# Semaphore numbering moved to start at one: seeding of the producer/consumer, slot and phase semaphores, and the matching wait levels

A Trainium2 kernel in raw Bass, reviewed for correctness before it was run.

## The reference

~~~python
import jax, jax.numpy as jnp
from jax import lax
import numpy as np
D_MODEL = 1024
BATCH = 1
SEQ = 1024
DEPTH = 2
HEAD_DIM = 64
N_MLSTM_HEADS = D_MODEL // (2 * HEAD_DIM)
N_SB_HEADS = D_MODEL // (2 * HEAD_DIM)
D_MLSTM = N_MLSTM_HEADS * HEAD_DIM
D_SB = N_SB_HEADS * HEAD_DIM
D_MIX = D_MLSTM + D_SB
D_FF = 4 * D_MODEL
CONV_WIDTH = 4
MLSTM_CHUNK = 64
SB_BLOCK = 128
NORM_EPS = 1e-6
D_IN_PROJ = 4 * D_MLSTM + 2 * N_MLSTM_HEADS + 3 * D_SB
kernel_name = "hymba_mlstm_stickbreaking_trunk"
def _rmsnorm(x, g):
    xf = x.astype(jnp.float32)
    y = xf * lax.rsqrt(jnp.mean(xf * xf, axis=-1, keepdims=True) + NORM_EPS)
    return y * g.astype(jnp.float32)
def _head_rmsnorm(y, g):
    B, S, H, d = y.shape
    return _rmsnorm(y, g.reshape(H, d))
def _causal_depthwise_conv(u, w, b):
    S = u.shape[1]
    up = jnp.pad(u, ((0, 0), (CONV_WIDTH - 1, 0), (0, 0)))
    y = b
    for j in range(CONV_WIDTH):
        y = y + up[:, j:j + S, :] * w[j]
    return y
def _to_heads(a, H):
    B, S, _ = a.shape
    return a.reshape(B, S, H, HEAD_DIM).transpose(0, 2, 1, 3).astype(jnp.float32)
def _mlstm_chunkwise(q, k, v, i_pre, f_pre):
    B, H, S, d = q.shape
    L = MLSTM_CHUNK
    nc = S // L
    q = q * (d ** -0.5)
    logf = jax.nn.log_sigmoid(f_pre)
    def to_chunks(a):
        return jnp.moveaxis(a.reshape(B, H, nc, L, *a.shape[3:]), 2, 0)
    tri = jnp.tril(jnp.ones((L, L), dtype=bool))
    def step(carry, inp):
        C, n, m_prev = carry
        qc, kc, vc, ic, fc = inp
        b = jnp.cumsum(fc, axis=-1)
        Dlog = jnp.where(tri, b[..., :, None] - b[..., None, :] + ic[..., None, :], -jnp.inf)
        m_inter = b + m_prev[..., None]
        m = jnp.maximum(m_inter, jnp.max(Dlog, axis=-1))
        W = jnp.exp(Dlog - m[..., None]) * jnp.einsum('bhtd,bhsd->bhts', qc, kc)
        s_inter = jnp.exp(m_inter - m)
        num = s_inter[..., None] * jnp.einsum('bhtk,bhkv->bhtv', qc, C) + jnp.einsum('bhts,bhsv->bhtv', W, vc)
        den = s_inter * jnp.einsum('bhtk,bhk->bht', qc, n) + jnp.sum(W, axis=-1)
        h = num / jnp.maximum(jnp.abs(den), jnp.exp(-m))[..., None]
        b_last = b[..., -1]
        g = b_last[..., None] - b + ic
        m_new = jnp.maximum(b_last + m_prev, jnp.max(g, axis=-1))
        decay = jnp.exp(b_last + m_prev - m_new)
        w_s = jnp.exp(g - m_new[..., None])
        C_new = decay[..., None, None] * C + jnp.einsum('bhs,bhsk,bhsv->bhkv', w_s, kc, vc)
        n_new = decay[..., None] * n + jnp.einsum('bhs,bhsk->bhk', w_s, kc)
        return (C_new, n_new, m_new), h
    init = (jnp.zeros((B, H, d, d), jnp.float32), jnp.zeros((B, H, d), jnp.float32),
            jnp.zeros((B, H), jnp.float32))
    _, hs = lax.scan(step, init, (to_chunks(q), to_chunks(k), to_chunks(v), to_chunks(i_pre), to_chunks(logf)))
    return jnp.moveaxis(hs, 0, 2).reshape(B, H, S, d)
def _stick_breaking(q, k, v):
    B, H, S, d = q.shape
    scale = d ** -0.5
    outs = []
    for blk in range(S // SB_BLOCK):
        t0 = blk * SB_BLOCK
        t1 = t0 + SB_BLOCK
        qb = q[:, :, t0:t1]
        kb = k[:, :, :t1]
        vb = v[:, :, :t1]
        z = jnp.einsum('bhtd,bhsd->bhts', qb, kb) * scale
        causal = jnp.arange(t1)[None, :] < (t0 + jnp.arange(SB_BLOCK))[:, None]
        log_1m_beta = jnp.where(causal, jax.nn.log_sigmoid(-z), 0.0)
        after = lax.cumsum(log_1m_beta, axis=3, reverse=True) - log_1m_beta
        A = jnp.where(causal, jnp.exp(jax.nn.log_sigmoid(z) + after), 0.0)
        outs.append(jnp.einsum('bhts,bhsv->bhtv', A, vb))
    return jnp.concatenate(outs, axis=2)
def setup_inputs(seed: int = 0) -> dict:
    key = jax.random.key(seed)
    ks = jax.random.split(key, 15)
    f32 = jnp.float32
    x = jax.random.normal(ks[0], (BATCH, SEQ, D_MODEL), f32)
    attn_norm_g = 1.0 + 0.02 * jax.random.normal(ks[1], (DEPTH, D_MODEL), f32)
    w_in = jax.random.normal(ks[2], (DEPTH, D_MODEL, D_IN_PROJ), f32) * D_MODEL ** -0.5
    conv_w = jax.random.normal(ks[3], (DEPTH, CONV_WIDTH, 2 * D_MLSTM), f32) * CONV_WIDTH ** -0.5
    conv_b = 0.02 * jax.random.normal(ks[4], (DEPTH, 2 * D_MLSTM), f32)
    b_igate = 0.1 * jax.random.normal(ks[5], (DEPTH, N_MLSTM_HEADS), f32)
    b_fgate = jnp.linspace(3.0, 6.0, N_MLSTM_HEADS, dtype=f32)[None, :] + 0.1 * jax.random.normal(ks[6], (DEPTH, N_MLSTM_HEADS), f32)
    q_norm_g = 1.0 + 0.02 * jax.random.normal(ks[7], (DEPTH, HEAD_DIM), f32)
    k_norm_g = 1.0 + 0.02 * jax.random.normal(ks[8], (DEPTH, HEAD_DIM), f32)
    out_norm_g = 1.0 + 0.02 * jax.random.normal(ks[9], (DEPTH, D_MIX), f32)
    w_out = jax.random.normal(ks[10], (DEPTH, D_MIX, D_MODEL), f32) * D_MIX ** -0.5
    mlp_norm_g = 1.0 + 0.02 * jax.random.normal(ks[11], (DEPTH, D_MODEL), f32)
    w_up = jax.random.normal(ks[12], (DEPTH, D_MODEL, D_FF), f32) * D_MODEL ** -0.5
    w_down = jax.random.normal(ks[13], (DEPTH, D_FF, D_MODEL), f32) * D_FF ** -0.5
    return {"x": x, "attn_norm_g": attn_norm_g, "w_in": w_in, "conv_w": conv_w, "conv_b": conv_b,
            "b_igate": b_igate, "b_fgate": b_fgate, "q_norm_g": q_norm_g, "k_norm_g": k_norm_g,
            "out_norm_g": out_norm_g, "w_out": w_out, "mlp_norm_g": mlp_norm_g, "w_up": w_up, "w_down": w_down}
def reference(x, attn_norm_g, w_in, conv_w, conv_b, b_igate, b_fgate, q_norm_g, k_norm_g,
              out_norm_g, w_out, mlp_norm_g, w_up, w_down):
    B, S, _ = x.shape
    o_qk, o_v, o_o, o_i, o_f = 0, 2 * D_MLSTM, 3 * D_MLSTM, 4 * D_MLSTM, 4 * D_MLSTM + N_MLSTM_HEADS
    o_sb = 4 * D_MLSTM + 2 * N_MLSTM_HEADS
    for l in range(DEPTH):
        h = _rmsnorm(x, attn_norm_g[l]).astype(x.dtype)
        p = h @ w_in[l]
        qk_m = jax.nn.silu(_causal_depthwise_conv(p[..., o_qk:o_v], conv_w[l], conv_b[l]))
        q_m = _to_heads(qk_m[..., :D_MLSTM], N_MLSTM_HEADS)
        k_m = _to_heads(qk_m[..., D_MLSTM:], N_MLSTM_HEADS)
        v_m = _to_heads(p[..., o_v:o_o], N_MLSTM_HEADS)
        o_gate = jax.nn.sigmoid(p[..., o_o:o_i].astype(jnp.float32))
        i_pre = (p[..., o_i:o_f] + b_igate[l]).astype(jnp.float32).transpose(0, 2, 1)
        f_pre = (p[..., o_f:o_sb] + b_fgate[l]).astype(jnp.float32).transpose(0, 2, 1)
        y_m = _mlstm_chunkwise(q_m, k_m, v_m, i_pre, f_pre).transpose(0, 2, 1, 3)
        y_m = _head_rmsnorm(y_m, out_norm_g[l, :D_MLSTM]).reshape(B, S, D_MLSTM) * o_gate
        q_s = _rmsnorm(_to_heads(p[..., o_sb:o_sb + D_SB], N_SB_HEADS), q_norm_g[l])
        k_s = _rmsnorm(_to_heads(p[..., o_sb + D_SB:o_sb + 2 * D_SB], N_SB_HEADS), k_norm_g[l])
        v_s = _to_heads(p[..., o_sb + 2 * D_SB:], N_SB_HEADS)
        y_s = _stick_breaking(q_s, k_s, v_s).transpose(0, 2, 1, 3)
        y_s = _head_rmsnorm(y_s, out_norm_g[l, D_MLSTM:]).reshape(B, S, D_SB)
        y = jnp.concatenate([y_m, y_s], axis=-1).astype(x.dtype)
        x = x + y @ w_out[l]
        h = _rmsnorm(x, mlp_norm_g[l]).astype(x.dtype)
        x = x + jnp.square(jax.nn.relu(h @ w_up[l])) @ w_down[l]
    return x
_drawn_inputs = setup_inputs
def setup_inputs(seed=0):
    import zlib
    import numpy as np
    out = dict(_drawn_inputs(seed))
    spreads = {}
    factors = {'conv_b': 5.895,
     'b_igate': 64.0,
     'q_norm_g': 8.0,
     'k_norm_g': 7.894,
     'out_norm_g': 3.326,
     'mlp_norm_g': 2.768}
    for name, (base, spread) in spreads.items():
        noise = np.random.default_rng([zlib.crc32(name.encode()), seed]).standard_normal(out[name].shape)
        drawn = base * np.exp(spread * noise) if base else spread * noise
        out[name] = __import__('jax').numpy.asarray(drawn.astype(out[name].dtype))
    for name, factor in factors.items():
        out[name] = (out[name] * factor).astype(out[name].dtype)
    return out
~~~

## The kernel before

This version passed the check below.

Parts that the change does not touch are left out, as marked.

~~~python
from contextlib import ExitStack
import concourse.bass as bass
from concourse import mybir
F32 = mybir.dt.float32
F32R = mybir.dt.float32r
BF16 = mybir.dt.bfloat16
I32 = mybir.dt.int32
ALU = mybir.AluOpType
ACT = mybir.ActivationFunctionType
AX = mybir.AxisListType
P = 128
EPS = 1e-6
NO_SIGN = 0x7FFFFFFF
MASKED = -float(2 ** 100)
def trunk(nc, x, attn_norm_g, w_in, conv_w, conv_b, b_igate, b_fgate, q_norm_g, k_norm_g,
          out_norm_g, w_out, mlp_norm_g, w_up, w_down, out):
    _, SEQ, D = x.shape
    DEPTH = w_in.shape[0]
    HD = q_norm_g.shape[1]
    NH = b_igate.shape[1]
    DH = NH * HD
    FF = w_up.shape[2]
    CW = conv_w.shape[1]
    TT = SEQ // P
    KT = D // P
    NPAIR = NH // 2
    HALF = 512
    SLOTS = 4
    GROUP = 2
    NG = FF // (GROUP * P)
    O_SB = 4 * DH + 2 * NH
    CH = NH * TT
    VW = HD + 1
    QSC = float(HD) ** -0.5
    SBLK = HALF // P
    assert SEQ == 2 * HALF and KT == 8 and TT == 8 and CH == 64 and HD == 64
    OUT_USES = KT // SLOTS
    STICK_SLOTS = 3
# ... lines 39 to 41 left out
    resid_d = nc.dram_tensor("resid_scratch", (SEQ, D), F32, kind="Internal").ap()
    rows_d = nc.dram_tensor("rows_scratch", (CH, P + 1), F32, kind="Internal").ap()
# ... lines 44 to 47 left out
    with ctx:
        def sb(stack, name, shape, dt=F32):
            return stack.enter_context(nc.sbuf_tensor(name, shape, dt))
        def sem(name):
            return ctx.enter_context(nc.semaphore(name))
# ... lines 53 to 73 left out
        psum = [ctx.enter_context(nc.psum_tensor(f"bank{i}", [P, 512], F32)) for i in range(8)]
# ... lines 75 to 87 left out
            nrow = sb(s, "nrow", [CH, P + 1])
            frow = sb(s, "frow", [CH, P])
        with ExitStack() as s:
            pre = sb(s, "pre", [P, CW - 1 + SEQ])
            qm = sb(s, "qm", [P, SEQ])
            km = sb(s, "km", [P, SEQ])
            sig = sb(s, "sig", [P, SEQ])
            qs = sb(s, "qs", [P, TT, P])
            vm = sb(s, "vm", [P, TT, 2, VW])
            og = sb(s, "og", [P, TT, P])
            nm = sb(s, "nm", [P, TT, 2, P + 1])
            kw = sb(s, "kw", [P, TT, P])
            state = sb(s, "state", [P, 2, 2 * VW])
            dec = sb(s, "dec", [P, TT, 2])
            dd = sb(s, "dd", [P, 2, 2])
            mss = sb(s, "mss", [P, 2 * TT])
        with ExitStack() as s:
            qkt = sb(s, "qkt", [P, 2, SEQ])
            vs = sb(s, "vs", [P, TT, P])
            sq = sb(s, "sq", [P, HALF])
            rs = sb(s, "rs", [P, HALF])
            sp_ = sb(s, "sp", [P, 3, HALF])
            sph = sb(s, "sph", [P, 3, 2, HALF], F32R)
            carry = sb(s, "carry", [P, 3, HALF])
            prob = sb(s, "prob", [P, 3, HALF])
            yss = sb(s, "yss", [P, SBLK])
        with ExitStack() as s:
            wo_more = sb(s, "wo_more", [P, SLOTS, 2, KT * P], F32R)
            rtile = sb(s, "rtile", [P, 2, D])
        with ExitStack() as s:
            hid = sb(s, "hid", [P, 2, 2, GROUP, SEQ], F32R)
            h1 = sb(s, "h1", [P, 2, HALF])
            h2 = sb(s, "h2", [P, 2, HALF])
        const_done = sem("const_done")
        x_loaded = [sem(f"x_loaded{t}") for t in range(TT)]
        raw_loaded = [sem(f"raw_loaded{s}") for s in range(SLOTS)]
        hi_done = [sem(f"hi_done{s}") for s in range(SLOTS)]
        lo_done = [sem(f"lo_done{s}") for s in range(SLOTS)]
        phase_done = {e: sem(f"phase_done_{e}") for e in ("pe", "act", "dve", "pool", "sp")}
        small_loaded = sem("small_loaded")
        gain_loaded = sem("gain_loaded")
        resid_stored = sem("resid_stored")
        out_stored = sem("out_stored")
        rows_stored = sem("rows_stored")
        nm_loaded = sem("nm_loaded")
        wg_loaded = sem("wg_loaded")
        rt_loaded = [sem(f"rt_loaded{i}") for i in range(2)]
        steps = {e.engine: sem(f"steps_{i}") for i, e in enumerate((nc.tensor, nc.scalar, nc.vector, nc.gpsimd, nc.sync))}
        ready = {}
        def flag(name, per_layer):
            ready[name] = (sem(name), per_layer)
        def level(name, l, n):
            s, per = ready[name]
            return l * per + n
        def raise_(ins, name):
            ins.then_inc(ready[name][0], 1)
        def await_(eng, name, l, n):
            eng.wait_ge(ready[name][0], level(name, l, n))
        NT = 3 * TT
        NU = 2 * (SBLK + 2 * SBLK)
        NH4 = 2 * 2
        flag("tile_ready", NT)
        flag("scale_ready", 2 * TT)
        flag("tile_turned", 2 * NT)
        flag("turn_hi", 2 * NT)
        flag("turn_lo", 2 * NT)
        flag("out_psum", 2 * TT)
        flag("resid_new", TT)
        flag("small_pe", 1)
        flag("wg_hi", 1)
        flag("wg_lo", 1)
        flag("gate_pe", 5)
        flag("gate_dve", 5)
        flag("gate_act", 2)
        flag("m_proj", 8 * NPAIR)
        flag("m_evac", 8 * NPAIR)
        flag("m_conv", 2 * NPAIR)
        flag("m_esig", 2 * NPAIR)
        flag("m_qk", 2 * NPAIR)
        flag("m_args", 2 * NPAIR)
        flag("m_masked", NPAIR)
        flag("m_exp", 2 * NPAIR)
        flag("m_kt", 2 * NPAIR)
        flag("m_kw", NPAIR)
        flag("m_qs", NPAIR)
        flag("m_s", 4 * NPAIR)
        flag("m_w", 4 * NPAIR)
        flag("m_u", (TT - 1) * NPAIR)
        flag("m_state", TT * NPAIR)
        flag("m_num", TT * NPAIR)
        flag("m_y", TT * NPAIR)
        flag("m_ysq", NPAIR)
        flag("m_yms", NPAIR)
        flag("m_yrs", NPAIR)
        flag("s_proj", 6 * NPAIR)
        flag("s_sq", 4 * NPAIR)
        flag("s_sum", 4 * NPAIR)
        flag("s_rs", 4 * NPAIR)
        flag("s_qk", 4 * NPAIR)
        flag("s_v", 2 * NPAIR)
        flag("u_z", NU * NPAIR)
        flag("u_abs", NU * NPAIR)
        flag("u_ln", NU * NPAIR)
        flag("u_sp", NU * NPAIR)
        flag("u_hi", NU * NPAIR)
        flag("u_lo", NU * NPAIR)
        flag("u_carry", NU * NPAIR)
        flag("u_e", NU * NPAIR)
        flag("u_prob", NU * NPAIR)
        flag("u_av", NU * NPAIR)
        flag("y_sq", NH4 * NPAIR)
        flag("y_ms", NH4 * NPAIR)
        flag("y_rs", NH4 * NPAIR)
        flag("y_done", NH4 * NPAIR)
        UPS = 2 * GROUP
        flag("up_psum", UPS * NG)
        flag("relu", UPS * NG)
        flag("square", UPS * NG)
        flag("hid_hi", UPS * NG)
        flag("hid_lo", UPS * NG)
        flag("down_psum", 2 * TT * NG)
        flag("down_add", 2 * TT * NG)
        PHASES = 6
        def part(eng):
            eng.sem_inc(steps[eng.engine], 1)
        def phase_end(eng, name):
            part(eng)
            eng.drain().then_inc(phase_done[name], 1)
        def phase_start(eng, l, n, *others):
            for o in others:
                eng.wait_ge(phase_done[o], l * PHASES + n)
            part(eng)
        def raw_k(s):
            return raw[:, s].rearrange("p (k n) -> p k n", k=KT)
        def spl_k(s, h):
            return spl[:, s, h].rearrange("p (k n) -> p k n", k=KT)
        def use(l, s, n):
            return l * uses_layer[s] + n
        use_m = [0] * SLOTS
        use_s = uses_m
        use_out = [uses_m[s] + uses_s[s] for s in range(SLOTS)]
        use_mlp = [use_out[s] + OUT_USES for s in range(SLOTS)]
        units = [(j, b, k) for j in range(2) for b in range(2) for k in reversed(range(SBLK * (b + 1)))]
        assert len(units) == NU
        E_BANKS = (0, 1, 2, 3, 6, 7)
        def span(n):
            _, b, k = units[n]
            diag = k >= SBLK * b
            c0 = (k - SBLK * b) * P if diag else 0
            return c0, c0 + P if diag else 0, diag
        def top(n):
            _, b, k = units[n]
            return k == SBLK * (b + 1) - 1
        def y_bank(q):
            return psum[4 + q % 2]
        PASSES = ((0, 0), (0, 1), (1, 0))
        ROW_W, ROW_B, ROW_Q, ROW_K = 0, CW * KT, (CW + 1) * KT, (CW + 1) * KT + 1
        N_SMALL = ROW_K + 1
        SMALL_DMAS = 8
        block = ctx.enter_context(nc.Block())
        @block.sync
        def _(sp):
            for t in range(TT):
                sp.dma_start(resid[:, t], xin_v[:, t]).then_inc(x_loaded[t], 16)
            def load(s, l, n, dst, src):
                sp.wait_ge(lo_done[s], use(l, s, n))
                part(sp)
                sp.dma_start(dst, src).then_inc(raw_loaded[s], 16)
            with sp.Fori(0, DEPTH) as l:
                w_in_v = w_in[l].rearrange("(k p) n -> p k n", p=P)
                w_up_v = w_up[l].rearrange("(k p) n -> p k n", p=P)
                with sp.Fori(0, NPAIR) as hp:
                    for s in range(SLOTS):
                        load(s, l, use_m[s] + hp, raw_k(s), w_in_v[:, :, bass.ds(s * DH + hp * P, P)])
                load(3, l, use_out[3], raw[:, 3], w_out[l, 3 * P:4 * P, :])
                with sp.Fori(0, NPAIR) as hp:
                    for s in range(STICK_SLOTS):
                        load(s, l, use_s[s] + hp, raw_k(s), w_in_v[:, :, bass.ds(O_SB + s * DH + hp * P, P)])
                for s in range(STICK_SLOTS):
                    load(s, l, use_out[s], raw[:, s], w_out[l, s * P:(s + 1) * P, :])
                for s in range(SLOTS):
                    load(s, l, use_out[s] + 1, raw[:, s], w_out[l, (SLOTS + s) * P:(SLOTS + s + 1) * P, :])
                phase_start(sp, l, 4, "pe", "act", "dve", "pool")
                sp.wait_ge(resid_stored, l * 16 + 16)
                for t in range(TT):
                    if t >= 2:
                        await_(sp, "resid_new", l, t - 1)
                    sp.dma_start(rtile[:, t % 2], resid_v[:, t]).then_inc(rt_loaded[t % 2], 16)
                with sp.Fori(0, NG) as g:
                    for s in range(GROUP):
                        load(s, l, use_mlp[s] + g, raw_k(s), w_up_v[:, :, bass.ds((g * GROUP + s) * P, P)])
                    for s in range(GROUP):
                        load(GROUP + s, l, use_mlp[GROUP + s] + g, raw[:, GROUP + s],
                             w_down[l, bass.ds((g * GROUP + s) * P, P), :])
            phase_start(sp, DEPTH - 1, PHASES, "dve")
            sp.dma_start(out_v, resid[:]).then_inc(out_stored, 16)
            sp.wait_ge(out_stored, 16)
        @block.tensor
        def _(pe):
            def turn(l, n):
                await_(pe, "tile_ready", l, n + 1)
                for b in range(2):
                    i = 2 * n + b
                    if i >= 4:
                        await_(pe, "turn_lo", l, i - 3)
                    for k in range(4):
                        ins = pe.transpose(psum[i % 4][:, k * P:(k + 1) * P],
                                           turned[:, n % 2, (4 * b + k) * P:(4 * b + k + 1) * P], ident[:])
                    raise_(ins, "tile_turned")
            def project_f(l, s, n, banks, done):
                pe.wait_ge(lo_done[s], use(l, s, n) + 1)
                for h in range(2):
                    for k in range(KT):
                        for i, (a, b) in enumerate(PASSES):
                            ins = pe.matmul(psum[banks[h]][:], spl_k(s, a)[:, k, :],
                                            act_t[:, b, k, h * HALF:(h + 1) * HALF],
                                            start=(k == 0 and i == 0), stop=(k == KT - 1 and i == 2))
                    raise_(ins, done)
            def project_t(l, slots, n, place, done, per_bank):
                for s in slots:
                    pe.wait_ge(lo_done[s], use(l, s, n) + 1)
                for t in range(TT):
                    for k in range(KT):
                        for i, (a, b) in enumerate(PASSES):
                            rhs = spl[:, slots[0]:slots[-1] + 1, b, k * P:(k + 1) * P]
                            ins = pe.matmul(place(t), act_t[:, a, k, t * P:(t + 1) * P], rhs,
                                            start=(k == 0 and i == 0), stop=(k == KT - 1 and i == 2))
                    if t % per_bank == per_bank - 1:
                        raise_(ins, done)
            def up(l, g, first=False):
                for i in range(UPS):
                    s, h = i // 2, i % 2
                    if h == 0:
                        pe.wait_ge(lo_done[s], use(l, s, use_mlp[s] + g) + 1)
                    if not first:
                        await_(pe, "square", l, UPS * g + i + 1 - UPS)
                    for k in range(KT):
                        for q, (a, b) in enumerate(PASSES):
                            ins = pe.matmul(psum[i][:], spl_k(s, a)[:, k, :], act_t[:, b, k, h * HALF:(h + 1) * HALF],
                                            start=(k == 0 and q == 0), stop=(k == KT - 1 and q == 2))
                    raise_(ins, "up_psum")
            def down(l, g, buf, first=False):
                for s in range(GROUP):
                    pe.wait_ge(lo_done[GROUP + s], use(l, GROUP + s, use_mlp[GROUP + s] + g) + 1)
                for i in range(2 * TT):
                    t, h = i // 2, i % 2
                    if i == 0:
                        await_(pe, "hid_lo", l, UPS * g + UPS)
                    if not (first and i < 4):
                        await_(pe, "down_add", l, 2 * TT * g + i - 3)
                    for k in range(GROUP):
                        for q, (a, b) in enumerate(PASSES):
                            ins = pe.matmul(psum[4 + i % 4][:], hid[:, buf, a, k, t * P:(t + 1) * P],
                                            spl[:, GROUP + k, b, h * HALF:(h + 1) * HALF],
                                            start=(k == 0 and q == 0), stop=(k == GROUP - 1 and q == 2))
                    raise_(ins, "down_psum")
            pe.wait_ge(const_done, 1)
            with pe.Fori(0, DEPTH) as l:
                phase_start(pe, l, 0, "act", "dve")
                pe.wait_ge(small_loaded, (l + 1) * (16 * SMALL_DMAS))
                part(pe)
                raise_(pe.transpose(psum[7][:, 0:N_SMALL], small_rows[0:N_SMALL, :], ident[0:N_SMALL, 0:N_SMALL]), "small_pe")
                for t in range(TT):
                    turn(l, t)
                phase_end(pe, "pe")
                phase_start(pe, l, 1, "act", "dve")
                await_(pe, "wg_lo", l, 1)
                for t in range(TT):
                    for k in range(KT):
                        for i, (a, b) in enumerate(PASSES):
                            ins = pe.matmul(psum[0][:, t * 2 * NH:(t + 1) * 2 * NH],
                                            act_t[:, a, k, t * P:(t + 1) * P], wg[:, b, k, :],
                                            start=(k == 0 and i == 0), stop=(k == KT - 1 and i == 2))
                raise_(ins, "gate_pe")
                await_(pe, "gate_dve", l, 2)
                pe.matmul(psum[1][0:CH, 0:P], glog[:].rearrange("p t h -> p (t h)"), tri_f[:], start=True, stop=True)
                raise_(pe.matmul(psum[2][0:CH, 0:P], gi[:].rearrange("p t h -> p (t h)"), ident[:],
                                 start=True, stop=True), "gate_pe")
                await_(pe, "gate_dve", l, 3)
                part(pe)
                pe.matmul(psum[3][0:1, 0:CH], brow[:, P - 1:P], ident[0:CH, 0:CH], start=True, stop=True)
                raise_(pe.matmul(psum[3][0:1, CH:2 * CH], cmax[:, 1, 64 + P - 1:64 + P], ident[0:CH, 0:CH],
                                 start=True, stop=True), "gate_pe")
                await_(pe, "gate_dve", l, 4)
                part(pe)
                raise_(pe.matmul(psum[4][0:CH, 0:1], mprev[:, :], ident[0:1, 0:1], start=True, stop=True), "gate_pe")
                await_(pe, "gate_dve", l, 5)
                part(pe)
                pe.transpose(psum[5][:, 0:CH], arow[:], ident[0:CH, 0:CH])
                raise_(pe.transpose(psum[5][:, CH:2 * CH], frow[:], ident[0:CH, 0:CH]), "gate_pe")
                phase_end(pe, "pe")
                phase_start(pe, l, 2, "act", "dve")
                with pe.Fori(0, NPAIR) as hp:
# ... lines 381 to 421 left out
                with pe.Fori(0, NPAIR) as hp:
# ... lines 423 to 430 left out
                        raise_(pe.matmul(psum[6 + n % 2][:], head_ones[:], sq[:], start=True, stop=True), "s_sum")
                    await_(pe, "s_qk", l, 4 * hp + 4)
                    await_(pe, "s_v", l, 2 * hp + 2)
                    def scores(n):
                        j, b, k = units[n]
                        c0, c1, diag = span(n)
                        hs = slice(j * HD, (j + 1) * HD)
                        await_(pe, "u_prob", l, NU * hp + max(n + 1 - len(E_BANKS), 0))
                        e = psum[E_BANKS[n % len(E_BANKS)]]
                        ins = pe.matmul(e[:, c0:HALF], qkt[hs, 1, k * P:(k + 1) * P], qkt[hs, 0, b * HALF + c0:(b + 1) * HALF],
                                        start=True, stop=False, skip_group_check=True)
                        if diag:
                            ins = pe.matmul(e[:, c0:c1], ident_b[:], after_mask[:], start=False, stop=False, skip_group_check=True)
                        raise_(ins, "u_z")
                    def exponents(n):
                        c0, c1, diag = span(n)
                        e = psum[E_BANKS[n % len(E_BANKS)]]
                        await_(pe, "u_lo", l, NU * hp + n + 1)
                        for h in range(2):
                            ins = pe.matmul(e[:, c0:HALF], suffix[:], sph[:, n % 3, h, c0:HALF], start=False,
                                            stop=(h == 1 and c1 == HALF), skip_group_check=True)
                        if c1 < HALF:
                            await_(pe, "u_carry", l, NU * hp + n)
                            ins = pe.matmul(e[:, c1:HALF], minus_ones[:], carry[:, n % 3, c1:HALF], start=False,
                                            stop=True, skip_group_check=True)
                        raise_(ins, "u_e")
                    def values(n):
                        j, b, k = units[n]
                        c0, c1, diag = span(n)
                        await_(pe, "u_prob", l, NU * hp + n + 1)
                        if top(n) and 2 * j + b >= 2:
                            await_(pe, "y_done", l, NH4 * hp + 2 * j + b - 1)
                        y = y_bank(2 * j + b)
                        for q in range(c0 // P, SBLK):
                            ins = pe.matmul(y[:, q * HD:(q + 1) * HD], prob[:, n % 3, q * P:(q + 1) * P],
                                            vs[:, k, j * HD:(j + 1) * HD], start=top(n), stop=(k == 0), skip_group_check=True)
                        raise_(ins, "u_av")
                    for n in range(NU + 4):
                        if 0 <= n - 3 < NU:
                            exponents(n - 3)
                        if n < NU:
                            scores(n)
                        if 0 <= n - 4 < NU:
                            values(n - 4)
                phase_end(pe, "pe")
                phase_start(pe, l, 4, "act", "dve")
                for t in range(TT):
                    turn(l, TT + t)
                for s in range(SLOTS):
                    pe.wait_ge(lo_done[s], use(l, s, use_out[s]) + 2)
                await_(pe, "turn_lo", l, 4 * TT)
                for t in range(TT):
                    for h in range(2):
                        if t >= 2:
                            await_(pe, "resid_new", l, t - 1)
                        bank = psum[4 + 2 * (t % 2) + h]
                        for k in range(KT):
                            w = spl if k < SLOTS else wo_more
                            for i, (a, b) in enumerate(PASSES):
                                ins = pe.matmul(bank[:], act_t[:, a, k, t * P:(t + 1) * P],
                                                w[:, k % SLOTS, b, h * HALF:(h + 1) * HALF],
                                                start=(k == 0 and i == 0), stop=(k == KT - 1 and i == 2))
                        raise_(ins, "out_psum")
                    if t >= 1:
                        turn(l, 2 * TT + t - 1)
                turn(l, 3 * TT - 1)
                phase_end(pe, "pe")
                phase_start(pe, l, 5, "act", "dve")
                up(l, 0, first=True)
                up(l, 1)
                down(l, 0, 0, first=True)
                with pe.Fori(0, NG // 2 - 1) as m:
                    up(l, 2 * m + 2)
                    down(l, 2 * m + 1, 1)
                    up(l, 2 * m + 3)
                    down(l, 2 * m + 2, 0)
                down(l, NG - 1, 1)
                phase_end(pe, "pe")
        @block.scalar
        def _(act):
            def hi(s, l, n, dst):
                act.wait_ge(raw_loaded[s], (use(l, s, n) + 1) * 16)
                act.activation(dst, raw[:, s], ACT.Copy).then_inc(hi_done[s], 1)
            def turn_hi(l, n):
                t = n % TT
                for b in range(2):
                    await_(act, "tile_turned", l, 2 * n + b + 1)
                    raise_(act.activation(act_t[:, 0, 4 * b:4 * b + 4, t * P:(t + 1) * P],
                                          psum[(2 * n + b) % 4][:].rearrange("p (k n) -> p k n", k=4), ACT.Copy), "turn_hi")
            def tile_scale(l, n, t):
                if n >= 2:
                    await_(act, "tile_turned", l, 2 * (n - 1))
                act.activation(turned[:, n % 2], resid[:, t], ACT.Square, accum_out=ssq[:, n % 2:n % 2 + 1])
                act.drain()
                act.activation(ssq[:, n % 2:n % 2 + 1], ssq[:, n % 2:n % 2 + 1], ACT.Ln, bias=eps_c[:, 0:1], scale=1.0 / D)
                act.drain()
                raise_(act.activation(rst[:, n % 2:n % 2 + 1], ssq[:, n % 2:n % 2 + 1], ACT.Exp, scale=-0.5), "scale_ready")
            act.preload_act_table_set("natural_log_exp_and_others")
            act.wait_ge(const_done, 1)
            with act.Fori(0, DEPTH) as l:
                phase_start(act, l, 0, "pe", "dve")
# ... lines 532 to 605 left out
                with act.Fori(0, NPAIR) as hp:
# ... lines 607 to 639 left out
                    def finish(n):
                        j, b, k = units[n]
                        if k:
                            return
                        q = 2 * j + b
                        await_(act, "u_av", l, NU * hp + n + 1)
# ... lines 646 to 661 left out
                for s in range(SLOTS):
                    hi(s, l, use_out[s] + 1, wo_more[:, s, 0])
                for t in range(TT):
                    turn_hi(l, TT + t)
                act.dma_start(gain[:], mlp_norm_g[l].unsqueeze(0).to_broadcast([P, D])).then_inc(gain_loaded, 16)
                for t in range(TT + 1):
                    if t < TT:
                        await_(act, "resid_new", l, t + 1)
                        tile_scale(l, 2 * TT + t, t)
                    if t >= 1:
                        turn_hi(l, 2 * TT + t - 1)
                await_(act, "out_psum", l, 2 * TT)
                for s in range(SLOTS):
                    hi(s, l, use_mlp[s], spl[:, s, 0])
                phase_end(act, "act")
                phase_start(act, l, 5, "pe", "dve")
                def hidden(l, g, buf, more):
                    for i in range(UPS + 1):
                        if i < UPS:
                            await_(act, "up_psum", l, UPS * g + i + 1)
                            if not (more == "first" and i < 2):
                                await_(act, "square", l, UPS * g + i - 1)
                            raise_(act.activation(h1[:, i % 2], psum[i][:], ACT.Relu), "relu")
                        if i >= 1:
                            q = i - 1
                            await_(act, "square", l, UPS * g + q + 1)
                            raise_(act.activation(hid[:, buf, 0, q // 2, (q % 2) * HALF:(q % 2 + 1) * HALF], h2[:, q % 2], ACT.Copy), "hid_hi")
                    if more:
                        for s in range(GROUP):
                            hi(s, l, use_mlp[s] + g + 1, spl[:, s, 0])
                def next_down(l, g):
                    await_(act, "down_psum", l, 2 * TT * (g + 1))
                    for s in range(GROUP, SLOTS):
                        hi(s, l, use_mlp[s] + g + 1, spl[:, s, 0])
                hidden(l, 0, 0, "first")
                hidden(l, 1, 1, "yes")
                next_down(l, 0)
                with act.Fori(0, NG // 2 - 2) as m:
                    hidden(l, 2 * m + 2, 0, "yes")
                    next_down(l, 2 * m + 1)
                    hidden(l, 2 * m + 3, 1, "yes")
                    next_down(l, 2 * m + 2)
                hidden(l, NG - 2, 0, "yes")
                next_down(l, NG - 3)
                hidden(l, NG - 1, 1, None)
                next_down(l, NG - 2)
                phase_end(act, "act")
        @block.gpsimd
        def _(pool):
            def lo(s, l, n, dst):
                pool.wait_ge(hi_done[s], use(l, s, n) + 1)
                pool.tensor_tensor(dst[:, 1], raw[:, s], dst[:, 0].bitcast(F32), ALU.subtract).then_inc(lo_done[s], 1)
            def select(dst, value, op, step):
                pool.memset(dst, value)
                pool.drain()
                pool.affine_select(out=dst, in_=dst, compare_op=op, fill=0.0, base=0, pattern=[[step, P]],
                                   channel_multiplier=-step)
                pool.drain()
            select(ident[:], 1.0, ALU.is_equal, 1)
            select(tri_f[:], 1.0, ALU.is_ge, 1)
            select(minus_ones[:], -1.0, ALU.is_ge, -1)
            pool.tensor_copy(suffix[:], minus_ones[:])
            pool.drain()
            select(minus_ones[:], MASKED, ALU.is_ge, -1)
            pool.tensor_copy(after_mask[:], minus_ones[:])
            pool.tensor_copy(ident_b[:], ident[:])
            pool.drain()
            pool.memset(minus_ones[:], -1.0)
            pool.memset(head_ones[:], 0.0)
            pool.memset(eps_c[:, 0:1], EPS)
            pool.memset(eps_c[:, 1:2], HD * EPS)
            pool.drain()
            for j in range(2):
                pool.memset(head_ones[j * HD:(j + 1) * HD, j * HD:(j + 1) * HD], 1.0)
            pool.drain().then_inc(const_done, 1)
            with pool.Fori(0, DEPTH) as l:
                for s in range(SLOTS):
                    lo(s, l, use_m[s], spl[:, s])
                await_(pool, "wg_hi", l, 1)
                raise_(pool.tensor_tensor(wg[:, 1], wg_raw[:], wg[:, 0].bitcast(F32), ALU.subtract), "wg_lo")
                phase_end(pool, "pool")
                phase_end(pool, "pool")
                with pool.Fori(0, NPAIR) as hp:
                    await_(pool, "m_args", l, 2 * hp + 2)
                    part(pool)
                    view = nm[:].rearrange("p c j t -> p (c j) t")[:, :, 0:P]
                    raise_(pool.affine_select(out=view, in_=view, compare_op=ALU.is_ge, fill=MASKED, base=0,
                                              pattern=[[0, 2 * TT], [1, P]], channel_multiplier=-1), "m_masked")
                    for s in range(SLOTS):
                        lo(s, l, use_m[s] + hp + 1, spl[:, s])
                phase_end(pool, "pool")
                phase_start(pool, l, 3, "pe", "dve", "act")
                with pool.Fori(0, NPAIR) as hp:
                    for s in range(STICK_SLOTS):
                        lo(s, l, use_s[s] + hp + 1, spl[:, s])
                    for n in range(NU):
                        c0, c1, diag = span(n)
                        await_(pool, "u_sp", l, NU * hp + n + 1)
                        await_(pool, "u_carry", l, NU * hp + n)
                        await_(pool, "u_e", l, NU * hp + max(n - 1, 0))
                        part(pool)
                        dst, src = carry[:, (n + 1) % 3], carry[:, n % 3]
# ... lines 764 to 769 left out
                for s in range(SLOTS):
                    lo(s, l, use_out[s] + 1, wo_more[:, s])
                for s in range(SLOTS):
                    lo(s, l, use_mlp[s], spl[:, s])
                phase_end(pool, "pool")
                def hid_lo(l, g, buf, more):
# ... lines 776 to 780 left out
                    if more:
                        for s in range(GROUP):
                            lo(s, l, use_mlp[s] + g + 1, spl[:, s])
                def next_down(l, g):
                    for s in range(GROUP, SLOTS):
                        lo(s, l, use_mlp[s] + g + 1, spl[:, s])
                hid_lo(l, 0, 0, True)
                hid_lo(l, 1, 1, True)
# ... lines 789 to 800 left out
        def _(dve):
# ... lines 802 to 808 left out
            def normed_tile(l, n, t, scale_no):
                await_(dve, "scale_ready", l, scale_no)
                raise_(dve.scalar_tensor_tensor(out=turned[:, n % 2], in0=resid[:, t], scalar=rst[:, n % 2:n % 2 + 1],
                                                in1=gain[:], op0=ALU.mult, op1=ALU.mult), "tile_ready")
            dve.wait_ge(const_done, 1)
            with dve.Fori(0, DEPTH) as l:
                phase_start(dve, l, 0, "pe", "act")
# ... lines 816 to 879 left out
                with dve.Fori(0, NPAIR) as hp:
# ... lines 881 to 889 left out
                    for w, dst in ((0, qm), (1, km)):
                        await_(dve, "m_evac", l, 8 * hp + 2 * w + 2)
                        def tap(j):
                            return small_cols[:, bass.ds(ROW_W + j * KT + w * NPAIR + hp, 1)]
                        dve.tensor_scalar(dst[:], pre[:, 0:SEQ], tap(0), small_cols[:, bass.ds(ROW_B + w * NPAIR + hp, 1)],
                                          ALU.mult, ALU.add)
# ... lines 896 to 966 left out
                with dve.Fori(0, NPAIR) as hp:
# ... lines 968 to 990 left out
                    def finish(n):
                        j, b, k = units[n]
                        if k:
                            return
                        q = 2 * j + b
                        await_(dve, "y_sq", l, NH4 * hp + q + 1)
# ... lines 997 to 1057 left out
_INS = ["x", "attn_norm_g", "w_in", "conv_w", "conv_b", "b_igate", "b_fgate", "q_norm_g", "k_norm_g", "out_norm_g",
        "w_out", "mlp_norm_g", "w_up", "w_down"]
def kernel(**inputs):
# ... lines 1061 to 1065 left out
    for name in _INS:
        a = np.ascontiguousarray(inputs[name])
        arrays[f"in_{name}"] = a
        args.append(nc.dram_tensor(f"in_{name}", a.shape, mybir.dt.from_np(a.dtype), kind="ExternalInput").ap())
    out = nc.dram_tensor("out_x", inputs["x"].shape, F32, kind="ExternalOutput").ap()
    trunk(nc, *args, out)
    r = run_bass_kernel_spmd(nc, [arrays], core_ids=[0])
    return r.results[0]["out_x"]
~~~

## The change

Every counter that marks a finished tile, a split weight slot or a phase now starts at one instead of zero, so no wait on these counters has a target of zero. GpSimd raises each listed semaphore once before it builds the constants. `level`, `phase_start` and the `lo_done` waits all add one to match. The sync engine now also waits for `const_done`, so that every engine starts counting only after the seeds are in place.

~~~diff
--- before.py
+++ after.py
@@ -133,13 +133,15 @@
         wg_loaded = sem("wg_loaded")
         rt_loaded = [sem(f"rt_loaded{i}") for i in range(2)]
         steps = {e.engine: sem(f"steps_{i}") for i, e in enumerate((nc.tensor, nc.scalar, nc.vector, nc.gpsimd, nc.sync))}
         ready = {}
+        from_one = [*lo_done, *phase_done.values()]
         def flag(name, per_layer):
             ready[name] = (sem(name), per_layer)
+            from_one.append(ready[name][0])
         def level(name, l, n):
             s, per = ready[name]
-            return l * per + n
+            return l * per + n + 1
         def raise_(ins, name):
             ins.then_inc(ready[name][0], 1)
         def await_(eng, name, l, n):
             eng.wait_ge(ready[name][0], level(name, l, n))
@@ -214,9 +216,9 @@
             part(eng)
             eng.drain().then_inc(phase_done[name], 1)
         def phase_start(eng, l, n, *others):
             for o in others:
-                eng.wait_ge(phase_done[o], l * PHASES + n)
+                eng.wait_ge(phase_done[o], l * PHASES + n + 1)
             part(eng)
         def raw_k(s):
             return raw[:, s].rearrange("p (k n) -> p k n", k=KT)
         def spl_k(s, h):
@@ -248,10 +250,11 @@
         @block.sync
         def _(sp):
             for t in range(TT):
                 sp.dma_start(resid[:, t], xin_v[:, t]).then_inc(x_loaded[t], 16)
+            sp.wait_ge(const_done, 1)
             def load(s, l, n, dst, src):
-                sp.wait_ge(lo_done[s], use(l, s, n))
+                sp.wait_ge(lo_done[s], use(l, s, n) + 1)
                 part(sp)
                 sp.dma_start(dst, src).then_inc(raw_loaded[s], 16)
             with sp.Fori(0, DEPTH) as l:
                 w_in_v = w_in[l].rearrange("(k p) n -> p k n", p=P)
@@ -294,9 +297,9 @@
                         ins = pe.transpose(psum[i % 4][:, k * P:(k + 1) * P],
                                            turned[:, n % 2, (4 * b + k) * P:(4 * b + k + 1) * P], ident[:])
                     raise_(ins, "tile_turned")
             def project_f(l, s, n, banks, done):
-                pe.wait_ge(lo_done[s], use(l, s, n) + 1)
+                pe.wait_ge(lo_done[s], use(l, s, n) + 2)
                 for h in range(2):
                     for k in range(KT):
                         for i, (a, b) in enumerate(PASSES):
                             ins = pe.matmul(psum[banks[h]][:], spl_k(s, a)[:, k, :],
@@ -304,9 +307,9 @@
                                             start=(k == 0 and i == 0), stop=(k == KT - 1 and i == 2))
                     raise_(ins, done)
             def project_t(l, slots, n, place, done, per_bank):
                 for s in slots:
-                    pe.wait_ge(lo_done[s], use(l, s, n) + 1)
+                    pe.wait_ge(lo_done[s], use(l, s, n) + 2)
                 for t in range(TT):
                     for k in range(KT):
                         for i, (a, b) in enumerate(PASSES):
                             rhs = spl[:, slots[0]:slots[-1] + 1, b, k * P:(k + 1) * P]
@@ -317,9 +320,9 @@
             def up(l, g, first=False):
                 for i in range(UPS):
                     s, h = i // 2, i % 2
                     if h == 0:
-                        pe.wait_ge(lo_done[s], use(l, s, use_mlp[s] + g) + 1)
+                        pe.wait_ge(lo_done[s], use(l, s, use_mlp[s] + g) + 2)
                     if not first:
                         await_(pe, "square", l, UPS * g + i + 1 - UPS)
                     for k in range(KT):
                         for q, (a, b) in enumerate(PASSES):
@@ -327,9 +330,9 @@
                                             start=(k == 0 and q == 0), stop=(k == KT - 1 and q == 2))
                     raise_(ins, "up_psum")
             def down(l, g, buf, first=False):
                 for s in range(GROUP):
-                    pe.wait_ge(lo_done[GROUP + s], use(l, GROUP + s, use_mlp[GROUP + s] + g) + 1)
+                    pe.wait_ge(lo_done[GROUP + s], use(l, GROUP + s, use_mlp[GROUP + s] + g) + 2)
                 for i in range(2 * TT):
                     t, h = i // 2, i % 2
                     if i == 0:
                         await_(pe, "hid_lo", l, UPS * g + UPS)
@@ -476,9 +479,9 @@
                 phase_start(pe, l, 4, "act", "dve")
                 for t in range(TT):
                     turn(l, TT + t)
                 for s in range(SLOTS):
-                    pe.wait_ge(lo_done[s], use(l, s, use_out[s]) + 2)
+                    pe.wait_ge(lo_done[s], use(l, s, use_out[s]) + 3)
                 await_(pe, "turn_lo", l, 4 * TT)
                 for t in range(TT):
                     for h in range(2):
                         if t >= 2:
@@ -710,8 +713,10 @@
         def _(pool):
             def lo(s, l, n, dst):
                 pool.wait_ge(hi_done[s], use(l, s, n) + 1)
                 pool.tensor_tensor(dst[:, 1], raw[:, s], dst[:, 0].bitcast(F32), ALU.subtract).then_inc(lo_done[s], 1)
+            for s in from_one:
+                pool.sem_inc(s, 1)
             def select(dst, value, op, step):
                 pool.memset(dst, value)
                 pool.drain()
                 pool.affine_select(out=dst, in_=dst, compare_op=op, fill=0.0, base=0, pattern=[[step, P]],
~~~

## The check

The check is the build for the chip, then a run in the instruction-level simulator with its race detector on. The run must end, and the outputs must be finite and agree with the reference within bounds. The ways it can end:

A. it passes
B. a data race: two accesses to the same memory (SBUF, PSUM or DRAM) that nothing orders, a PSUM bank conflict among them
C. a semaphore race: a wait that different increments can meet, or an increment or clear that is not ordered with a wait and can change what the wait sees
D. deadlock or hang: instructions wait on each other for ever, whether the build finds the cycle, the simulator stops, or the run times out
E. NaN or inf turns up in an output or on the way
F. wrong values: finite, but they differ from the reference by more than the check allows
G. a read of memory that was never written or still holds another tile's data, or an access out of bounds
H. the build refuses the kernel: no space, an operand or instruction that the hardware rules do not allow, or a check of the builder such as low-precision accumulation
I. the chip stops the program with an error

## The review, before the run

The change moves no data. What can break is the set of seeded semaphores against the set of shifted waits, and the order of the seeds against all other increments and waits.

**Which semaphores are seeded.** `from_one = [*lo_done, *phase_done.values()]` is built after both exist, and `flag` appends each new one. All 60 `flag` calls stand before the engine bodies, so the GpSimd loop sees 4 + 5 + 60 = 69 semaphores, each once. `raw_loaded`, `hi_done`, `x_loaded`, `rt_loaded`, the DMA counters and `const_done` are not seeded, and their waits are unchanged (`(use(l, s, n) + 1) * 16`, `hi_done ... + 1`). Sets and shifts agree.

**Flags.** `await_` goes through `level`, which now adds one. With GpSimd's seed, a wait for n events still needs n events.
- `scores(0)`, first trip: `u_prob` level 0 becomes 1, met by the seed.
- GpSimd's `u_carry` and `u_e` at n = 0: 1, met by the seed.
- `up(l, 1)`: `square` target is i + 2, which is the seed plus i + 1 squares, as before.

**Slots.** A slot's first `load` waits for 1 (seed only), and its first projection waits for 2 (seed plus one split).
- For slots 0 to 2, `use_out` is 4 + 4 = 8. The output wait is 8 + 3 = 11, which is the seed plus ten splits, covering both w_out loads.
- For slot 3, `use_out` is 4 and the wait is 7, which is the seed plus six.
- `up` and `down` go from +1 to +2. All seven visible `lo_done` waits moved.

**Phases.** Six `phase_end` calls per layer give 12 over two layers. The last SP wait is 1·6 + 6 + 1 = 13, which is the seed plus 12. The first `phase_start` waits for 1.

**Order of the seeds.** Each seeded semaphore that another engine raises now has GpSimd as a second incrementer next to its own producer, so the two must be ordered.
- GpSimd issues the 69 `sem_inc` first. Several drains follow, then `pool.drain().then_inc(const_done, 1)`. The Trainium skill's "PSUM — Partial Sum Buffer" page says a drain waits until the engine is idle, so `const_done` covers the seeds.
- PE, ACT and DVE each run `wait_ge(const_done, 1)` before their layer loop, ahead of any raise or seeded wait.
- SP had no such wait. It now has `sp.wait_ge(const_done, 1)` before the first `load`; the x loads ahead of it touch only `x_loaded`.
- GpSimd's own raises (`lo_done`, `wg_lo`, `m_masked`, `u_carry`, `hid_lo` and, through `phase_end`, `phase_done["pool"]`) follow in its program order, after drains.

The seed is therefore always the first increment. No wait for 1 can be met by a different one, and no producer increment is unordered with it.

**Deadlock.** GpSimd reaches `const_done` without waiting on another engine. SP's new wait cannot close a cycle.

**Buffers and banks.** Every reuse of `raw`, `spl`, `turned`, `hid`, `prob` and the PSUM banks is guarded by the same event count as before. No shape, dtype, allocation or arithmetic changed.

**Build.** There are no new semaphores. `sem_inc` on GpSimd is already in use through `part(pool)`. Targets gain only a constant in expressions that already held constants.

**Least trust.** The least certain place is the seeding loop with its second incrementing engine, since every semaphore whose increments are visible had one producer before. A detector that forbids two incrementers outright would object, but the `const_done` chain gives a total order. The other doubt is a raw wait on `lo_done`, `phase_done` or a `ready` entry inside left-out lines. It would pass one event early and show as a data race. The visible style goes through helpers throughout, and the diff shifts every raw one in sight.

A 0.81, B 0.04, C 0.07, D 0.03, E 0.005, F 0.01, G 0.01, H 0.02, I 0.005

Forecast: A

## The result

The version passed the check.

## Which parts matter

Each of these was run through the same check:

- the change without its part at lines 218 to 253 (from `eng.wait_ge(phase_done[o], l * PHASES + n)`) of the kernel before: failed with a data race ("RaceCondition: Single-core race (core 0) / WRITE(raw) without proper synchronization with prior op WRITE(raw) that updates raw_loaded0 to 16, but this WRITE only waited on raw_loaded0 >= 0. Both are SDMA packets (numbered per (queue, engine) ring, over the whole run, in the order their producers registered them): prior is packets on HWDGE queue of SP (qSPDynamicHW) engines 0,1,2,3,4,5,6,7,8,9,10,11,12,13,14,15 (#8 on engine 0); current is packets on HWDGE queue of SP (qSPDynamicHW) engines 0,1,2,3,4,5,6,7,8,9,10,11,12,13,14,15 (#12 on engine 0): same rin")
- the change without its part at lines 308 to 321 (from `pe.wait_ge(lo_done[s], use(l, s, n) + 1)`) of the kernel before: failed with a data race ("RaceCondition: Single-core race (core 0) / READ(spl) without proper synchronization with prior op WRITE(spl) which is Activation instruction #86, but this READ is only synchronized with Activation instructions through #85. / Prior Instruction I-4342 : ACT Activation wait:S[raw_loaded2]>=R[Activation_tmp_4335] out=[dt.float32r@spl_set+4096:[[8192, 128], [1, 1024]]] in=[dt.float32@raw_set+2048:[[4096, 128], [1, 1024]], 0, 1, 0] func=ActivationFunctionType.Copy  update:S[hi_done2]++1")
- the change without its part at lines 480 to 714 (from `pe.wait_ge(lo_done[s], use(l, s, use_out[s]) + 2)`) of the kernel before: deadlocked ("DeadlockException: Deadlock detected! / simulate(): machine quiescent with 8 timeline(s) still parked — deadlock: /   core 0 I-360: parked on SemWait { wait: SyncWait { sync_type: semaphore, id: 122, ant_name: Some("phase_done_act"), wait_mode: sem_ge_reg, wait_value: None, wait_reg: Some("PE_tmp_356") }, receive_overhead_ns: 12 }")

## Why

In the printed code the change keeps every wait tied to the same event as before, because one seed per counter is matched by one extra count in every wait on it. The seed is also ordered before every other increment of that counter.

**Slot reuse by the loads.** A load may overwrite `raw[:, s]` only after GpSimd has split its earlier contents. `sp.wait_ge(lo_done[s], use(l, s, n) + 1)` asks for the seed plus that many splits. The first load of a slot needs 1, and the second needs 2, the seed and one split. `lo` waits on `hi_done`, and `hi` waits on `raw_loaded`, so the second load comes after the first has landed.

The run without the part at lines 218 to 253 shows the slip. The second load of slot 0 then asks for 1, which the seed alone meets. The detector names a prior write "that updates raw_loaded0 to 16", the first load of that slot, while the new write "only waited on raw_loaded0 >= 0". That part also holds the `phase_start` shift and `sp.wait_ge(const_done, 1)`, so the run gives no verdict on those two lines. By arithmetic, an unshifted phase wait would pass one phase early (not run alone).

**Projection reads of `spl`.** `pe.wait_ge(lo_done[s], use(l, s, n) + 2)` needs the seed plus every split up to and including that of this use. The run without the part at lines 308 to 321, the waits of `project_t` and `up`, read `spl` while synchronized with Activation "only … through #85" and not with #86.

The racing write updates `hi_done2`, and its offset 4096 is slot 2 at 2·1024 elements per slot. `up` uses only slots 0 and 1, and the other `lo_done` waits stayed shifted, so the racing read belongs to `project_t`. Its loop trip is not counted here.

**The seeds.** `for s in from_one: pool.sem_inc(s, 1)` gives each of 4 + 5 + 60 = 69 semaphores its first count. The run without the part at lines 480 to 714 drops this loop and the shift of the output wait, and it deadlocks with PE parked on `phase_done_act`.

In code order, PE runs `phase_start(pe, l, 0, "act", "dve")` before any `phase_end(pe, "pe")`. The scalar engine runs `phase_start(act, l, 0, "pe", "dve")` before any `phase_end(act, "act")`. Each asks for 1 at layer 0, and without the seed only the other's later `phase_end` could supply it. The parked wait fits this cycle. The message does not give the layer.

**Order of seed against producers.** GpSimd issues the seeds before its drains and before `pool.drain().then_inc(const_done, 1)`. PE, ACT and SP visibly wait on `const_done` before their first shifted wait, and DVE waits on it before its layer loop. GpSimd's own raises come later in its program order. In the printed code the seed is therefore the first increment.

**Final counts.** At layer 0 the output waits come to 8 + 3 = 11 for slots 0 to 2, the seed plus ten splits. The final SP phase wait is 1·6 + 6 + 1 = 13, the seed plus twelve phase ends.

**Not settled.** No run leaves out the `project_f` shift, the `down` shift, the `level` shift or the SP `const_done` wait by itself. For SP, the first increment of `lo_done` can only be the seed in GpSimd's program order, so whether that wait is needed is open.

## On a chip

The numbering assumes that each seeded semaphore holds zero when the kernel starts; nothing shown establishes this for a run on a chip. Nothing shown says that the simulator models the event-accel deadlock that the Trainium skill's "VectorE: DVE Perf Modes" page reports for high rates of semaphore increments on trn2, and nothing shown tells whether this kernel comes near it.

## The review in hindsight

The forecast was right. Two steps decided it. The first compared the set of seeded semaphores, 4 + 5 + 60, with the set of shifted waits. The second placed the seeds ahead of `const_done`, which every other engine waits on. The left-out runs support the counting: unshifted loads and projections raced, and missing seeds deadlocked.

One small flaw is real. The review says "All seven visible `lo_done` waits moved", but the printed code has six: `load`, `project_f`, `project_t`, `up`, `down` and the output projection. All six were shifted, so the conclusion stands, yet a listing by name would have made the count checkable.

The review also predicted that a missed shift would "pass one event early and show as a data race". The runs without the shifts at lines 218 to 253 and 308 to 321 failed in that way. It did not name the opposite slip, shifted waits without seeds, whose deadlock the third run shows.

## What to carry to other kernels

When a counter's starting value moves, list every semaphore that is seeded and every wait on each, including raw waits that bypass the helper, and check that the two sets match. A wait left at the old level passes one event early and appeared here as a data race on the guarded buffer. Shifted waits without the seed ended in a deadlock here, with PE parked on a phase wait. Check also that the seed is ordered before every other increment of the same semaphore.
